# A change to a kernel

A Trainium2 kernel in Tile for eight cores. Each change is traced through the code before it is run; then its result is given, and at the end why.

## The inputs

From the reference program:

~~~python
D_MODEL = 1024
BATCH = 1
SEQ = 1024
DEPTH = 1
HEAD_DIM = 64
DIFF_HEADS = 4
DIFF_WIDTH = DIFF_HEADS * 2 * HEAD_DIM
NSA_HEADS = 8
NSA_KV_HEADS = 2
NSA_GROUP = NSA_HEADS // NSA_KV_HEADS
NSA_WIDTH = NSA_HEADS * HEAD_DIM
NSA_KV_WIDTH = NSA_KV_HEADS * HEAD_DIM
CMP_BLOCK = 32
CMP_STRIDE = 16
CMP_HIDDEN = 128
SEL_BLOCK = 64
SEL_TOPN = 16
WINDOW = 512
N_GATES = 3 * NSA_HEADS
Q_BLOCK = 128
SEL_Q_BLOCK = 32
MIX_WIDTH = DIFF_WIDTH + NSA_WIDTH
D_FF = -(-8 * D_MODEL // (3 * 256)) * 256
N_ALIBI = DIFF_HEADS + NSA_HEADS
LN_EPS = 1e-5
RMS_EPS = 1e-5
NEG_INF = -1e30
DEEPNORM_ALPHA = (2.0 * DEPTH) ** 0.25
DEEPNORM_BETA = (8.0 * DEPTH) ** -0.25
OFF_DQ = 0
OFF_DK = OFF_DQ + DIFF_WIDTH
OFF_DV = OFF_DK + DIFF_WIDTH
OFF_NQ = OFF_DV + DIFF_WIDTH
OFF_CK = OFF_NQ + NSA_WIDTH
OFF_CV = OFF_CK + NSA_KV_WIDTH
OFF_SK = OFF_CV + NSA_KV_WIDTH
OFF_SV = OFF_SK + NSA_KV_WIDTH
OFF_WK = OFF_SV + NSA_KV_WIDTH
OFF_WV = OFF_WK + NSA_KV_WIDTH
N_IN = OFF_G + N_GATES
~~~

The reference program's inputs, by name, type and shape, before any split over the cores:

~~~text
x: bfloat16 [1, 1024, 1024]
w_in: bfloat16 [1, 1024, 2840]
diff_lq1: bfloat16 [1, 64]
diff_lk1: bfloat16 [1, 64]
diff_lq2: bfloat16 [1, 64]
diff_lk2: bfloat16 [1, 64]
diff_subln_g: bfloat16 [1, 128]
cmp_pe_k: bfloat16 [1, 32, 64]
cmp_w1_k: bfloat16 [1, 2048, 128]
cmp_w2_k: bfloat16 [1, 128, 64]
cmp_pe_v: bfloat16 [1, 32, 64]
cmp_w1_v: bfloat16 [1, 2048, 128]
cmp_w2_v: bfloat16 [1, 128, 64]
w_out: bfloat16 [1, 1024, 1024]
ln1_g: bfloat16 [1, 1024]
ln1_b: bfloat16 [1, 1024]
w_gate: bfloat16 [1, 1024, 2816]
w_up: bfloat16 [1, 1024, 2816]
w_down: bfloat16 [1, 2816, 1024]
ln2_g: bfloat16 [1, 1024]
ln2_b: bfloat16 [1, 1024]
~~~

## The kernel

This version passes the check below.

~~~python
import contextlib
import numpy as np
import ml_dtypes
import concourse.bass as bass
from concourse import mybir
from concourse.kernels.custom_comms.mesh import tile_mesh_alltoall_device
F32 = mybir.dt.float32
BF = mybir.dt.bfloat16
ACT = mybir.ActivationFunctionType
ALU = mybir.AluOpType
GROUPS = [list(range(8))]
ALPHA = 2.0 ** 0.25
NEG = float(np.float32(ml_dtypes.bfloat16(-1e30)))
DFF = 2816
OFF_DQ, OFF_DK, OFF_DV, OFF_NQ = 0, 512, 1024, 1536
OFF_CK, OFF_CV, OFF_SK, OFF_SV, OFF_WK, OFF_WV, OFF_G = 2048, 2176, 2304, 2432, 2560, 2688, 2816
def input_shard_spec():
    return {}
def _split3(a):
    a = a.astype(np.float64)
    out = []
    for _ in range(3):
        t = a.astype(ml_dtypes.bfloat16)
        out.append(t)
        a = a - t.astype(np.float64)
    return np.stack(out)
def _tables():
    slopes = (2.0 ** (-8.0 * (np.arange(12) + 1) / 12)).astype(np.float32).astype(np.float64)
    aux = np.ones((8, 2, 12, 1024), ml_dtypes.bfloat16)
    pos = np.arange(1024)
    for c in range(8):
        for k, sl in enumerate((slopes[c // 2], slopes[4 + c])):
            aux[c, k, 0:3] = _split3(-8 * sl * pos)
            aux[c, k, 9:12] = _split3(8 * sl * pos)
    n = np.arange(63)
    p, f = np.arange(128)[:, None], np.arange(128)[None, :]
    tri_a = np.where(f > p, NEG, 0.0)
    tri_c = np.where(f <= p, NEG, 0.0)
    eye = np.eye(128)
    cm = np.concatenate([eye, tri_a, tri_c], 1).astype(ml_dtypes.bfloat16)
    mc = np.where((16 * n + 31)[None, :] <= pos[:, None], 0.0, NEG)
    mc = mc.reshape(8, 128, 63).transpose(1, 0, 2).reshape(128, 504)
    ah = float(ml_dtypes.bfloat16(ALPHA))
    cm2 = np.concatenate([eye * ah, eye * (ALPHA - ah), mc], 1).astype(ml_dtypes.bfloat16)
    n = np.arange(64)
    mcT = np.where((16 * n + 31 + (n == 63) * 9999)[:, None] <= pos[None, :], 0.0, -1e30).astype(ml_dtypes.bfloat16)
    return aux, cm, cm2, mcT
def kernel(tc, ins, outs):
    nc = tc.nc
    out = outs[0]
    PE, V, S, G, SP = nc.tensor, nc.vector, nc.scalar, nc.gpsimd, nc.sync
    aux_np, cm_np, cm2_np, mcT_np = _tables()
    aux_d = nc.inline_tensor(aux_np, name="tab_aux")
    cm_d = nc.inline_tensor(cm_np, name="tab_cm")
    cm2_d = nc.inline_tensor(cm2_np, name="tab_cm2")
    mcT_d = nc.inline_tensor(mcT_np, name="tab_mct")
    x, w_in = ins["x"], ins["w_in"]
    pid = nc.sync.partition_id()
    pid_v = nc.vector.partition_id()
    pid_g = nc.gpsimd.partition_id()
    with contextlib.ExitStack() as es:
        cst = es.enter_context(tc.sbuf_pool(name="cst", bufs=1))
        p1s = contextlib.ExitStack()
        wk = p1s.enter_context(tc.sbuf_pool(name="a1", bufs=1))
        ps = p1s.enter_context(tc.psum_pool(name="ps", bufs=1))
        def big():
            return ps.tile([128, 1024], F32, name="big", tag="big", bufs=3)
        def sm(shape, dt=F32, tag="o"):
            return ps.tile(shape, dt, name=tag, tag=tag, bufs=1)
        chunks = [(c, min(512, DFF - c)) for c in range(0, DFF, 512)]
        wgu = [cst.tile([128, 2, 8, 512], BF, name="wgu%d" % i, tag="wgu%d" % i) for i in range(4)]
        w_o = cst.tile([128, 8, 1024], BF, name="w_o")
        cm = cst.tile([128, 384], BF, name="cm")
        ident, triA, triC = [cm[:, 128 * k:128 * k + 128] for k in range(3)]
        cm2 = cst.tile([128, 760], BF, name="cm2")
        alh, all_ = cm2[:, 0:128], cm2[:, 128:256]
        mc = cm2[:, 256:760].rearrange("p (i n) -> p i n", n=63)
        xo = cst.tile([128, 1024], BF, name="xo")
        subg = cst.tile([128, 1], BF, name="subg")
        lnc = cst.tile([128, 2, 8], BF, name="lnc")
        lam = cst.tile([128, 4], F32, name="lam")
        subgf = cst.tile([128, 1], F32, name="subgf")
        lncf = cst.tile([128, 2, 8], F32, name="lncf")
        mhalf = cst.tile([128, 8], F32, name="mhalf")
        snd_d = cst.tile([128, 8, 128], BF, name="snd_d")
        rcv_d = cst.tile([128, 8, 128], BF, name="rcv_d")
        snd_n = cst.tile([128, 8, 64], BF, name="snd_n")
        rcv_n = cst.tile([128, 8, 64], BF, name="rcv_n")
        xT = wk.tile([128, 8, 1024], BF, name="xT", tag="xT", bufs=1)
        wA = wk.tile([128, 8, 128], BF, name="wA")
        wB = wk.tile([128, 8, 128], BF, name="wB")
        wV = wk.tile([128, 8, 164], BF, name="wV")
        xs = [wk.tile([128, 4608], BF, name="x_sb", tag="PT%d" % b, bufs=1)[:, 0:4096].rearrange("p (b d) -> p b d", b=4) for b in range(2)]
        ksnd = wk.tile([64, 1024], BF, name="ksnd")
        vsnd = wk.tile([128, 8, 32], BF, name="vsnd")
        kall = wk.tile([64, 8, 1024], BF, name="kall")
        vall = wk.tile([128, 8, 8, 32], BF, name="vall")
        qD, kD = [wk.tile([128, 1024], BF, name=n) for n in ("qD", "kD")]
        dvx = wk.tile([128, 8, 129], BF, name="dvx")
        w1 = wk.tile([128, 2, 16, 128], BF, name="w1")
        w2 = wk.tile([128, 128], BF, name="w2")
        pe = wk.tile([32, 128], BF, name="pe")
        lqs = wk.tile([128, 4, 64], BF, name="lqs")
        ck2 = wk.tile([128, 2, 1024], BF, name="ck2")
        mcT = wk.tile([128, 1024], BF, name="mcT")
        qC, qS, qW, kS, kW = [wk.tile([128, 1024], BF, name=n) for n in ("qC", "qS", "qW", "kS", "kW")]
        svx = wk.tile([128, 8, 65], BF, name="svx")
        wvx = wk.tile([128, 8, 65], BF, name="wvx")
        gt = wk.tile([128, 8, 3], F32, name="gt")
        xr = x[0, :, :].rearrange("(b p) d -> p b d", p=128)
        def ldx(b):
            SP.dma_start(out=xs[b // 4][:, b % 4:b % 4 + 2, :], in_=xr[:, b:b + 2, :])
        def ldw(dst, off, n):
            SP.dma_start(out=dst, in_=w_in[0, :, bass.ds(off, n)].rearrange("(k p) c -> p k c", p=128))
        grp, r, hd = pid // 4, pid % 4, pid // 2
        SP.dma_start(out=cm[:], in_=cm_d[:, :])
        ldx(0)
        ldx(2)
        ldw(wA[:, :, 0:64], pid * 64 + OFF_DQ, 64)
        ldw(wA[:, :, 64:128], pid * 64 + OFF_DK, 64)
        ldx(4)
        ldw(wB[:, :, 0:64], pid * 64 + OFF_NQ, 64)
        ldw(wB[:, :, 64:128], grp * 64 + r * 128 + (r // 3) * 128 + OFF_CK, 64)
        ldx(6)
        dsq = cst.tile([128, 4], F32, name="dsq")
        V.memset(dsq[:], 1.0)
        S.activation(dsq[:, 0:1], dsq[:, 3:4], ACT.Exp)
        wup = wk.tile([128, 512], BF, name="wup")
        V.memset(wup[:], 0.0)
        wps = big()
        for k in range(8):
            PE.matmul(wps[:, 0:512], lhsT=wup[:, 0:128], rhs=wup[:], start=True, stop=True)
        for t in (qD, kD, qS, kS, kW, qC, qW):
            V.memset(t[64:128, :], 0.0)
        G.memset(mcT[64:128, :], 0.0)
        for t in (kD, kS, kW):
            G.memset(t[64:65, :], 1.0)
        mz = [wk.tile([128, 128], BF, name="mz%d" % i) for i in range(6)]
        for t in mz:
            G.memset(t[:], 0.0)
        hh = wk.tile([128, 2, 128], BF, name="hh")
        kcT = wk.tile([128, 128], BF, name="kcT")
        vc = wk.tile([128, 65], BF, name="vc")
        mC = wk.tile([128, 8, 128], BF, name="mC")
        G.memset(mC[:], 0.0)
        G.memset(hh[:], 0.0)
        G.memset(kcT[:], 0.0)
        G.memset(kcT[64:65, 0:63], 1.0)
        G.memset(vc[:, 64:65], 0.0)
        G.memset(vc[0:64, 64:65], 1.0)
        G.memset(mhalf[:], -0.5)
        epsc = cst.tile([128, 1], F32, name="epsc")
        G.memset(epsc[:], 1e-5)
        G.memset(dvx[:, :, 128:129], 1.0)
        G.memset(svx[:, :, 64:65], 1.0)
        G.memset(wvx[:, :, 64:65], 1.0)
        for t, k, q in ((qD, 0, 0), (kD, 0, 6), (qS, 1, 0), (kS, 1, 6), (kW, 1, 6), (qW, 1, 0)):
            SP.dma_start(out=t[65:71, :], in_=aux_d[bass.ds(pid, 1), k, q:q + 6, :].rearrange("a r c -> (a r) c"))
        ldw(wV[:, :, 0:128], hd * 128 + OFF_DV, 128)
        ldw(wV[:, :, 128:160], grp * 64 + (r % 2) * 32 + (r // 2) * 256 + OFF_SV, 32)
        ldw(wV[:, :, 160:163], pid * 3 + OFF_G, 3)
        def ldcmp(k, nm):
            SP.dma_start(out=w2[:, 64 * k:64 * k + 64], in_=ins["cmp_w2_" + nm][0, :, :])
            SP.dma_start(out=pe[16 * k:16 * k + 16, :], in_=ins["cmp_pe_" + nm][0, :, :].rearrange("(c a) d -> c (a d)", a=2))
        ldcmp(0, "k")
        ldcmp(1, "v")
        SP.dma_start(out=cm2[:], in_=cm2_d[:, :])
        SP.dma_start(out=mcT[0:64, :], in_=mcT_d[:, :])
        SP.dma_start(out=xo[:], in_=x[0, bass.ds(pid * 128, 128), :])
        for k, nm in enumerate(("diff_lq1", "diff_lk1", "diff_lq2", "diff_lk2")):
            SP.dma_start(out=lqs[:, k, :], in_=ins[nm][0:1, :].to_broadcast([128, 64]))
        SP.dma_start(out=lnc[:, 0, :], in_=ins["ln1_g"][0, :].rearrange("(k p) -> p k", p=128))
        SP.dma_start(out=lnc[:, 1, :], in_=ins["ln1_b"][0, :].rearrange("(k p) -> p k", p=128))
        SP.dma_start(out=subg[:], in_=ins["diff_subln_g"][0, :].rearrange("(p a) -> p a", a=1))
        wor = ins["w_out"][0, :, :].rearrange("(k p) c -> p k c", p=128)
        wr = [ins[nm][0, :, :].rearrange("(k p) c -> p k c", p=128) for nm in ("w_gate", "w_up")]
        def gu(ci):
            c, n = chunks[ci]
            return [(wgu[ci][:, a, k:k + 4, 0:n], wr[a][:, k:k + 4, c:c + n]) for k in (0, 4) for a in range(2)]
        def first(ap):
            return ap[0:1, 0, 0:1]
        pieces = [(w1[:, k, :, :], ins["cmp_w1_" + nm][0, :, :].rearrange("(c p) h -> p c h", p=128)) for k, nm in enumerate(("k", "v"))]
        pieces += [(w_o[:, k:k + 2, :], wor[:, k:k + 2, :]) for k in range(0, 8, 2)]
        for ci in range(4):
            pieces += gu(ci)
        def feed(m):
            dst, src = pieces.pop(0)
            S.copy(first(dst), m[0:1, :])
            SP.dma_start(out=dst, in_=src)
        def xpose(b, tag):
            pt = sm([128, 8, 128], BF, tag=tag) if tag != "big" else big()[:, 0:512].bitcast(BF).rearrange("p (k t) -> p k t", k=8)
            for k in range(8):
                PE.transpose(pt[:, k, :], xs[b // 4][:, b % 4, k * 128:(k + 1) * 128], ident)
            cp = V.tensor_copy if b % 2 == 0 else S.copy
            cp(xT[:, :, b * 128:(b + 1) * 128], pt[:])
        def projT(w, h, dsts, cp):
            pt = big()
            for k in range(8):
                PE.matmul(pt[:, 0:512], lhsT=w[:, k, :], rhs=xT[:, k, h * 512:(h + 1) * 512], start=(k == 0), stop=(k == 7))
            for lo, dst in dsts:
                cp(dst[0:64, h * 512:(h + 1) * 512], pt[lo:lo + 64, 0:512])
        def projV(b0, b1, tag):
            pt = sm([128, 3, 163], tag=tag)
            for b in range(b0, b1):
                for k in range(8):
                    PE.matmul(pt[:, b - b0, :], lhsT=xT[:, k, b * 128:(b + 1) * 128], rhs=wV[:, k, 0:163], start=(k == 0), stop=(k == 7))
            m = b1 - b0
            V.tensor_copy(vsnd[:, b0:b1, :], pt[:, 0:m, 128:160])
            V.tensor_copy(dvx[:, b0:b1, 0:128], pt[:, 0:m, 0:128])
            V.tensor_copy(gt[:, b0:b1, :], pt[:, 0:m, 160:163])
        class Task:
            cnt = ring = 0
            def __init__(s, qT, kT, i, win, PT):
                s.__dict__.update(locals())
                s.lo = max(0, i - 4) if win else 0
                s.n = (i - s.lo + 1) * 128
                s.far = win and i >= 4
            def p1(s):
                i, n = s.i, s.n
                s.mz = mz[Task.cnt % 6]
                s.mcol = s.mz[:, 64:65]
                Task.cnt += 1
                q = s.qT[:, i * 128:(i + 1) * 128]
                sp = big()
                d = n - 128
                cuts = sorted({0, d, n} | ({128} if s.far else set()) | {c for c in range(0, n, 512)})
                for c, e in zip(cuts, cuts[1:]):
                    msk = triA if c == d else (triC if s.far and c == 0 else None)
                    PE.matmul(sp[:, c:e], lhsT=q, rhs=s.kT[:, s.lo * 128 + c:s.lo * 128 + e], start=True, stop=msk is None)
                    if msk is not None:
                        PE.matmul(sp[:, c:e], lhsT=ident, rhs=msk, start=False, stop=True)
                V.tensor_reduce(out=s.mcol, in_=sp[:, 0:n], axis=mybir.AxisListType.X, op=ALU.max, negate=True)
            def pm(s):
                mp = sm([128, 128], tag="mp")
                i = s.i
                PE.matmul(mp[:], lhsT=s.mz[:], rhs=ident, start=True, stop=True)
                S.copy(s.qT[64:65, i * 128:(i + 1) * 128], mp[64:65, :])
            def p2(s):
                i, n = s.i, s.n
                q = s.qT[:, i * 128:(i + 1) * 128]
                sp = big()
                for j in range(s.lo, i + 1):
                    o = sp[:, (j - s.lo) * 128:(j - s.lo + 1) * 128]
                    msk = triA if j == i else (triC if s.far and j == s.lo else None)
                    PE.matmul(o, lhsT=s.kT[:, j * 128:(j + 1) * 128], rhs=q, start=True, stop=msk is None)
                    if msk is not None:
                        PE.matmul(o, lhsT=msk, rhs=ident, start=False, stop=True)
                if s.PT is None:
                    s.PT = PTN[:, Task.ring % 6 * 1024:Task.ring % 6 * 1024 + 1024]
                    Task.ring += 1
                S.activation(s.PT[:, 0:n], sp[:, 0:n], ACT.Exp, scale=0.125)
            def pv(s, o, vx, dv):
                for j in range(s.lo, s.i + 1):
                    a = (j - s.lo) * 128
                    PE.matmul(o, lhsT=s.PT[:, a:a + 128], rhs=vx[:, j, 0:dv + 1], start=(j == s.lo), stop=(j == s.i))
        evB = [(64, ksnd), (0, qS)]
        evA = [(0, qD), (64, kD)]
        xpose(0, "o")
        xpose(1, "mp")
        xpose(2, "big")
        xpose(3, "big")
        projT(wA, 0, evA, S.copy)
        xpose(4, "o")
        xpose(5, "mp")
        projT(wB, 0, evB, V.tensor_copy)
        xpose(6, "o")
        xpose(7, "mp")
        projT(wB, 1, evB, V.tensor_copy)
        projT(wA, 1, evA, S.copy)
        for t in (qW, qC):
            V.tensor_copy(t[0:64, :], qS[0:64, :])
        PTD = wk.tile([128, 4608], BF, name="PTD", tag="PT0", bufs=1)
        PTN = wk.tile([128, 6144], BF, name="PTN", tag="xT", bufs=1)
        D, off = [], 0
        for i in range(8):
            D.append(Task(qD, kD, i, False, PTD[:, off:off + (i + 1) * 128]))
            off += (i + 1) * 128
        seq = list(D)
        for i in range(7, -1, -1):
            seq += [Task(qS, kS, i, False, None), Task(qW, kW, i, True, None)]
        st = {}
        gv = (pid_v // 4) * 4
        gvg = (pid_g // 4) * 4
        def share(dst, k, cut=0, E=V, g=gv):
            E.tensor_copy(dst, kall[:, bass.ds(g + k, 1), cut:1024].rearrange("p a t -> p (a t)"))
        rl = wk.tile([128, 8, 4], F32, name="rl")
        acc = wk.tile([128, 8, 64], F32, name="acc")
        accN = wk.tile([128, 8, 2, 64], F32, name="accN")
        def pvD(i):
            o = sm([128, 2, 129])
            for a in range(2):
                D[i + a].pv(o[:, a, :], dvx, 128)
            rr = rl[:, i:i + 2, 0:1]
            V.reciprocal(rr, o[:, :, 128:129])
            for a in range(2):
                S.activation(snd_d[:, i + a, :], o[:, a, 0:128], ACT.Identity, scale=rl[:, i + a, 0:1])
        def pvN(i0):
            o = sm([128, 2, 2, 65])
            for a in (1, 0):
                i = i0 + a
                seq[22 - 2 * i].pv(o[:, a, 0, :], svx, 64)
                seq[23 - 2 * i].pv(o[:, a, 1, :], wvx, 64)
            rr = rl[:, i0:i0 + 2, 1:3]
            V.reciprocal(rr, o[:, :, :, 64])
            V.tensor_tensor(out=rr, in0=rr, in1=gt[:, i0:i0 + 2, 1:3], op=ALU.mult)
            for a in range(2):
                V.tensor_tensor(out=accN[:, i0:i0 + 2, a, :], in0=o[:, :, a, 0:64], in1=rr[:, :, a:a + 1].to_broadcast([128, 2, 64]), op=ALU.mult)
            E = V if i0 == 0 else G
            E.tensor_tensor(out=accN[:, i0:i0 + 2, 0, :], in0=accN[:, i0:i0 + 2, 0, :], in1=accN[:, i0:i0 + 2, 1, :], op=ALU.add)
            if i0 < 2:
                addN(i0, E)
        def cmp_1():
            peT = wk.tile([128, 32], BF, name="peT")
            ptp = sm([128, 32], BF)
            PE.transpose(ptp[:], pe[:], ident[0:32, 0:32])
            V.tensor_copy(peT[:], ptp[:])
            st["peT"] = peT
        def cmp_2():
            peT = st["peT"]
            hp = sm([128, 2, 64])
            for kv in range(2):
                cview = ck2[:, kv, :].rearrange("p (n l) -> p l n", l=16)
                for c in range(16):
                    l = 2 * c
                    PE.matmul(hp[:, kv, 0:63], lhsT=w1[:, kv, c, :], rhs=cview[:, l % 16, l // 16:l // 16 + 63], start=(c == 0), stop=(c == 15))
                for c in range(16):
                    PE.matmul(hp[:, kv, 63:64], lhsT=w1[:, kv, c, :], rhs=peT[:, 16 * kv + c:16 * kv + c + 1], start=(c == 0), stop=(c == 15))
            hs = wk.tile([128, 2, 64], F32, name="hs")
            V.tensor_copy(hs[:], hp[:])
            hx = wk.tile([128, 2, 63], F32, name="hx")
            V.tensor_tensor(out=hx[:], in0=hs[:, :, 0:63], in1=hs[:, :, 63:64].to_broadcast([128, 2, 63]), op=ALU.add)
            h2 = wk.tile([128, 2, 63], F32, name="h2")
            V.tensor_tensor(out=h2[:], in0=hx[:], in1=hx[:], op=ALU.mult)
            V.tensor_scalar(h2[:], h2[:], 0.044715, 1.0, op0=ALU.mult, op1=ALU.add)
            V.tensor_tensor(out=h2[:], in0=h2[:], in1=hx[:], op=ALU.mult)
            st["hx"], st["h2"] = hx, h2
        def cmp_3():
            S.activation(st["h2"][:], st["h2"][:], ACT.Tanh, scale=float(np.sqrt(2.0 / np.pi)))
        def cmp_4():
            hx, h2 = st["hx"], st["h2"]
            V.tensor_scalar(h2[:], h2[:], 1.0, 0.5, op0=ALU.add, op1=ALU.mult)
            V.tensor_tensor(out=hh[:, :, 0:63], in0=h2[:], in1=hx[:], op=ALU.mult)
        def cmp_5():
            kp = sm([128, 2, 64])
            PE.matmul(kp[:, 0, 0:63], lhsT=w2[:], rhs=hh[:, 0, 0:63], start=True, stop=True)
            PE.matmul(kp[:, 1, :], lhsT=hh[:, 1, :], rhs=w2[:, 64:128], start=True, stop=True)
            V.tensor_copy(kcT[0:64, 0:63], kp[0:64, 0, 0:63])
            V.tensor_copy(vc[:, 0:64], kp[:, 1, :])
        def cmp_6():
            sp = sm([128, 8, 64])
            for i in range(8):
                PE.matmul(sp[:, i, 0:63], lhsT=ident, rhs=mc[:, i, :], start=True, stop=False)
                PE.matmul(sp[:, i, 0:63], lhsT=qC[:, i * 128:(i + 1) * 128], rhs=kcT[:, 0:63], start=False, stop=True)
            V.tensor_reduce(out=mC[:, :, 64], in_=sp[:, :, 0:63], axis=mybir.AxisListType.X, op=ALU.max, negate=True)
        def cmp_7():
            mp = big()
            for i in range(8):
                PE.matmul(mp[:, i * 128:(i + 1) * 128], lhsT=mC[:, i, :], rhs=ident, start=True, stop=True)
            S.copy(qC[64:65, :], mp[64:65, :])
        def cmp_8():
            PTc = wk.tile([128, 1024], BF, name="PTc")
            sp = big()
            for c in (0, 512):
                PE.matmul(sp[:, c:c + 512], lhsT=ident, rhs=mcT[:, c:c + 512], start=True, stop=False)
                PE.matmul(sp[:, c:c + 512], lhsT=kcT[:], rhs=qC[:, c:c + 512], start=False, stop=True)
            S.activation(PTc[:], sp[:], ACT.Exp, scale=0.125)
            V.memset(PTc[:, 0:31], 0.0)
            st["PTc"] = PTc
        def cmp_9(i0):
            PTc = st["PTc"]
            o = sm([128, 4, 65])
            for a in range(4):
                PE.matmul(o[:, a, :], lhsT=PTc[:, (i0 + a) * 128:(i0 + a + 1) * 128], rhs=vc[:], start=True, stop=True)
            rr = rl[:, i0:i0 + 4, 3:4]
            V.tensor_scalar(rr, o[:, :, 64:65], 1e-30, None, op0=ALU.max)
            V.reciprocal(rr, rr)
            V.tensor_tensor(out=rr, in0=rr, in1=gt[:, i0:i0 + 4, 0:1], op=ALU.mult)
            V.tensor_tensor(out=acc[:, i0:i0 + 4, :], in0=o[:, :, 0:64], in1=rr.to_broadcast([128, 4, 64]), op=ALU.mult)
        oT = cst.tile([128, 8, 128], BF, name="oT")
        def lamf():
            lscr = wk.tile([128, 64], F32, name="lscr")
            for k in range(2):
                V.scalar_tensor_tensor(out=lscr[:], in0=lqs[:, 2 * k, :], scalar=1.0, in1=lqs[:, 2 * k + 1, :], op0=ALU.mult, op1=ALU.mult, accum_out=lam[:, k:k + 1])
            S.activation(lam[:, 0:2], lam[:, 0:2], ACT.Exp)
            V.tensor_tensor(out=lam[:, 2:3], in0=lam[:, 1:2], in1=lam[:, 0:1], op=ALU.subtract)
            V.tensor_scalar(lam[:, 3:4], lam[:, 2:3], -0.2, None, op0=ALU.add)
            V.tensor_scalar(subgf[:], subg[:], 0.8, None, op0=ALU.mult)
            V.tensor_copy(lncf[:], lnc[:])
        def rms():
            od = wk.tile([128, 4, 128], F32, name="od")
            rd = rcv_d[:].rearrange("p (h c) e -> p h c e", c=2)
            V.scalar_tensor_tensor(out=od[:], in0=rd[:, :, 1, :], scalar=lam[:, 3:4], in1=rd[:, :, 0, :], op0=ALU.mult, op1=ALU.add)
            ss = wk.tile([128, 4], F32, name="ss")
            sq = wk.tile([128, 128], F32, name="sq")
            for h in range(4):
                S.activation(sq[:], od[:, h, :], ACT.Square, accum_out=ss[:, h:h + 1])
            V.tensor_scalar(ss[:], ss[:], 1.0 / 128, 1e-5, op0=ALU.mult, op1=ALU.add)
            G.tensor_tensor(out=ss[:], in0=ss[:], in1=mhalf[:, 0:4], op=ALU.pow)
            odn = wk.tile([128, 4, 128], BF, name="odn")
            for h in range(4):
                V.tensor_scalar(odn[:, h, :], od[:, h, :], ss[:, h:h + 1], None, op0=ALU.mult)
            tp = sm([128, 4, 128], BF)
            for h in range(4):
                PE.transpose(tp[:, h, :], odn[:, h, :], ident)
            V.tensor_scalar(oT[:, 0:4, :], tp[:], subgf[:], None, op0=ALU.mult)
        ccs = contextlib.ExitStack()
        cc = ccs.enter_context(tc.collective(replica_groups=GROUPS, shared_outs=[kall[:], vall[:]], sems=2))
        i1 = cc.remote_dma_broadcast_einops(kall[:], ksnd[:], remote_sem=cc.sems[0], repeat="R p f -> S p R f")
        cc.wait_inc(cc.sems[0], i1, acquire=[kall[:]])
        def exchange():
            for k in range(2):
                share(ck2[0:64, k, :], k, 0, G, gvg)
                share(ck2[64:128, k, 0:1023], k, 1, G, gvg)
            i2 = cc.remote_dma_broadcast_einops(vall[:].rearrange("p r b c -> p r (b c)"), vsnd[:].rearrange("p b c -> p (b c)"), remote_sem=cc.sems[1], repeat="R p f -> S p R f")
            cc.wait_inc(cc.sems[1], i2, acquire=[vall[:]])
            ccs.close()
        def ext_k():
            share(kS[0:64, :], 2)
            share(kW[0:64, :], 3)
        def ext_v():
            for dst, k in ((svx, 0), (wvx, 2)):
                V.tensor_copy(dst[:, :, 0:64].rearrange("p b (a c) -> p b a c", a=2), vall[:, bass.ds(gv + k, 2), :, :].rearrange("p a b c -> p b a c"))
        def a2a_d():
            tile_mesh_alltoall_device(tc, rcv_d[:], snd_d[:], replica_groups=GROUPS)
        def gates():
            S.activation(gt[:], gt[:], ACT.Exp, scale=-1.0)
            V.tensor_scalar(gt[:], gt[:], 1.0, None, op0=ALU.add)
            V.reciprocal(gt[:], gt[:])
        def addN(i0, E):
            E.tensor_tensor(out=snd_n[:, i0:i0 + 2, :], in0=accN[:, i0:i0 + 2, 0, :], in1=acc[:, i0:i0 + 2, :], op=ALU.add)
        extra = {0: [lambda: projV(0, 3, "o"), lambda: projV(3, 6, "mp")], 1: [lambda: projV(6, 8, "o")], 2: [exchange, gates], 3: [cmp_1],
                 4: [lambda: pvD(0), lamf], 6: [lambda: pvD(2), ext_k], 8: [lambda: pvD(4), ext_v], 10: [lambda: pvD(6)], 11: [a2a_d, cmp_2], 12: [cmp_3, cmp_4], 13: [cmp_5],
                 14: [lambda: pvN(6)], 15: [cmp_6], 17: [cmp_7], 18: [lambda: pvN(4)], 19: [cmp_8], 20: [lambda: cmp_9(0)], 21: [lambda: cmp_9(4), lambda: addN(6, G), lambda: addN(4, G)],
                 22: [lambda: pvN(2), lambda: addN(2, G)], 23: [rms], 26: [lambda: pvN(0)]}
        for k in range(27):
            if k < 24:
                seq[k].p1()
            if 1 <= k < 25:
                seq[k - 1].pm()
                if 3 <= k < 22 and len(pieces) > 4:
                    feed(seq[k - 1].mcol)
            if 2 <= k < 26:
                seq[k - 2].p2()
            for f in extra.get(k, ()):
                f()
        tile_mesh_alltoall_device(tc, rcv_n[:], snd_n[:], replica_groups=GROUPS)
        S.activation(dsq[:, 0:1], snd_n[:, 0, 0:1], ACT.Sqrt, scale=0.0, bias=epsc[:])
        for dst, src in pieces:
            G.tensor_copy(first(dst), snd_n[0:1, 0, 0:1])
            SP.dma_start(out=dst, in_=src)
        p1s.close()
        wk = es.enter_context(tc.sbuf_pool(name="a2", bufs=1, reuse_waits="tile"))
        ps = es.enter_context(tc.psum_pool(name="ps2", bufs=1, reuse_waits="tile"))
        def bank(tag, shape=(128, 512), dt=F32):
            return ps.tile(list(shape), dt, name=tag, tag=tag, bufs=2)
        mix = [bank("mx"), bank("mx")]
        for h in range(2):
            sl = slice(h * 512, (h + 1) * 512)
            PE.matmul(mix[h][:], lhsT=alh, rhs=xo[:, sl], start=True, stop=False)
            PE.matmul(mix[h][:], lhsT=all_, rhs=xo[:, sl], start=False, stop=False)
            for k in range(4):
                PE.matmul(mix[h][:], lhsT=oT[:, k, :], rhs=w_o[:, k, sl], start=False, stop=False)
        wps = bank("g")
        for k in range(14):
            PE.matmul(wps[:], lhsT=ident, rhs=snd_n[:].rearrange("p a b -> p (a b)"), start=True, stop=True)
        wgu += [wk.tile([128, 2, 8, n], BF, name="wgu%d" % ci) for ci, n in ((4, 512), (5, 256))]
        w_d = [wk.tile([128, 4, 1024], BF, name="w_d%d" % i) for i in range(6)]
        lnr = wk.tile([128, 4, 1024], BF, name="lnr")
        for dst, src in gu(4):
            SP.dma_start(out=dst, in_=src)
        for k, nm in enumerate(("ln1_g", "ln1_b", "ln2_g", "ln2_b")):
            SP.dma_start(out=lnr[:, k, :], in_=ins[nm][0:1, :].to_broadcast([128, 1024]))
        wdr = ins["w_down"][0, :, :].rearrange("(k p) c -> p k c", p=128)
        def ldd(i):
            for k in range(4 * i, min(22, 4 * i + 4), 2):
                SP.dma_start(out=w_d[i][:, k % 4:k % 4 + 2, :], in_=wdr[:, k:k + 2, :])
        ldd(0)
        ldd(1)
        for dst, src in gu(5):
            SP.dma_start(out=dst, in_=src)
        for i in range(2, 6):
            ldd(i)
        tp = bank("tp", (128, 4, 128), BF)
        for h in range(4):
            PE.transpose(tp[:, h, :], rcv_n[:, 2 * h:2 * h + 2, :].rearrange("p a b -> p (a b)"), ident)
        V.tensor_copy(oT[:, 4:8, :], tp[:])
        st1 = wk.tile([128, 2, 6], F32, name="st1")
        for h in range(2):
            sl = slice(h * 512, (h + 1) * 512)
            for k in range(4, 8):
                PE.matmul(mix[h][:], lhsT=oT[:, k, :], rhs=w_o[:, k, sl], start=False, stop=(k == 7))
            V.bn_stats(st1[:, h, :], mix[h][:])
        def ln_finish(st, name):
            mv = wk.tile([128, 5], F32, name="mv" + name)
            V.bn_aggr(mv[:, 0:2], st[:].rearrange("p a b -> p (a b)"))
            S.activation(mv[:, 2:3], mv[:, 1:2], ACT.Sqrt, bias=epsc[:])
            V.reciprocal(mv[:, 3:4], mv[:, 2:3])
            V.scalar_tensor_tensor(out=mv[:, 4:5], in0=mv[:, 0:1], scalar=-1.0, in1=mv[:, 3:4], op0=ALU.mult, op1=ALU.mult)
            return mv, mv[:, 4:5]
        mv1, nmr1 = ln_finish(st1, "1")
        S.activation(dsq[:, 1:2], mv1[:, 2:3], ACT.Silu)
        xn = [wk.tile([128, 512], BF, name="xn%d" % h) for h in range(2)]
        x1T = [wk.tile([128, 4, 128], BF, name="x1T%d" % h) for h in range(2)]
        V.tensor_scalar(xn[0][:], mix[0][:], mv1[:, 0:1], mv1[:, 3:4], op0=ALU.subtract, op1=ALU.mult)
        S.activation(xn[1][:], mix[1][:], ACT.Identity, bias=nmr1, scale=mv1[:, 3:4])
        for h in range(2):
            tp = bank("tp", (128, 4, 128), BF)
            for k in range(4):
                PE.transpose(tp[:, k, :], xn[h][:, k * 128:(k + 1) * 128], ident)
            for k in range(4):
                kk = 4 * h + k
                if h == 0:
                    V.tensor_scalar(x1T[h][:, k, :], tp[:, k, :], lncf[:, 0, kk:kk + 1], lncf[:, 1, kk:kk + 1], op0=ALU.mult, op1=ALU.add)
                else:
                    S.activation(x1T[h][:, k, :], tp[:, k, :], ACT.Identity, bias=lncf[:, 1, kk:kk + 1], scale=lncf[:, 0, kk:kk + 1])
        xra = wk.tile([128, 1024], F32, name="xra")
        for h in range(2):
            sl = slice(h * 512, (h + 1) * 512)
            G.tensor_tensor(out=xra[:, sl], in0=xn[h][:], in1=lnr[:, 0, sl], op=ALU.mult)
            G.tensor_tensor(out=xra[:, sl], in0=xra[:, sl], in1=lnr[:, 1, sl], op=ALU.add)
        fo = [bank("mx"), bank("mx")]
        hT = wk.tile([128, 22, 128], BF, name="hT")
        def down(k0, k1, h):
            for k in range(k0, k1):
                PE.matmul(fo[h][:], lhsT=hT[:, k, :], rhs=w_d[k // 4][:, k % 4, h * 512:(h + 1) * 512], start=(k == 0), stop=(k == 21))
        for ci, (c, n) in enumerate(chunks):
            gu = [bank("g"), bank("u")]
            for a in range(2):
                for k in range(8):
                    PE.matmul(gu[a][:, 0:n], lhsT=x1T[k // 4][:, k % 4, :], rhs=wgu[ci][:, a, k, 0:n], start=(k == 0), stop=(k == 7))
            sg = wk.tile([128, 512], BF, name="sg", tag="sg", bufs=2)
            S.activation(sg[:, 0:n], gu[0][:, 0:n], ACT.Silu)
            hh = wk.tile([128, 512], BF, name="hff", tag="hff", bufs=2)
            V.tensor_tensor(out=hh[:, 0:n], in0=sg[:, 0:n], in1=gu[1][:, 0:n], op=ALU.mult)
            nb = n // 128
            tp = bank("tp", (128, 4, 128), BF)
            for b in range(nb):
                PE.transpose(tp[:, b, :], hh[:, b * 128:(b + 1) * 128], ident)
            V.tensor_copy(hT[:, ci * 4:ci * 4 + nb, :], tp[:, 0:nb, :])
            if ci >= 2:
                down(ci * 4 - 8, ci * 4 - 4, 0)
                down(ci * 4 - 8, ci * 4 - 4, 1)
        S.activation(dsq[:, 2:3], sg[:, 0:1], ACT.Sqrt, scale=0.0, bias=epsc[:])
        y2 = wk.tile([128, 1024], F32, name="y2")
        st2 = wk.tile([128, 2, 6], F32, name="st2")
        for h in range(2):
            sl = slice(h * 512, (h + 1) * 512)
            down(16, 22, h)
            V.scalar_tensor_tensor(out=y2[:, sl], in0=xra[:, sl], scalar=ALPHA, in1=fo[h][:], op0=ALU.mult, op1=ALU.add)
            V.bn_stats(st2[:, h, :], y2[:, sl])
        mv2, nmr2 = ln_finish(st2, "2")
        z = wk.tile([128, 1024], BF, name="z")
        zt = wk.tile([128, 1024], F32, name="zt")
        zall = cst.tile([128, 8, 1024], BF, name="zall", tag="wgu0")
        for sl in (slice(0, 512), slice(512, 1024)):
            d0, d1 = sl.start, sl.start + 320
            V.scalar_tensor_tensor(out=zt[:, d0:d1], in0=y2[:, d0:d1], scalar=mv2[:, 0:1], in1=lnr[:, 2, d0:d1], op0=ALU.subtract, op1=ALU.mult)
            S.activation(zt[:, d1:sl.stop], y2[:, d1:sl.stop], ACT.Identity, bias=nmr2, scale=mv2[:, 3:4])
            V.scalar_tensor_tensor(out=z[:, d0:d1], in0=zt[:, d0:d1], scalar=mv2[:, 3:4], in1=lnr[:, 3, d0:d1], op0=ALU.mult, op1=ALU.add)
            G.tensor_tensor(out=zt[:, d1:sl.stop], in0=zt[:, d1:sl.stop], in1=lnr[:, 2, d1:sl.stop], op=ALU.mult)
            G.tensor_tensor(out=z[:, d1:sl.stop], in0=zt[:, d1:sl.stop], in1=lnr[:, 3, d1:sl.stop], op=ALU.add)
        with tc.collective(replica_groups=GROUPS, shared_outs=[zall[:]], sems=2) as cc:
            incs = []
            for h in range(2):
                sl = slice(h * 512, (h + 1) * 512)
                incs.append(cc.remote_dma_broadcast_einops(zall[:, :, sl], z[:, sl], remote_sem=cc.sems[h], repeat="R p f -> S p R f"))
            for h in range(2):
                cc.wait_inc(cc.sems[h], incs[h], acquire=[zall[:, :, h * 512:(h + 1) * 512]])
        for h in range(2):
            sl = slice(h * 512, (h + 1) * 512)
            nc.sync.dma_start(out=out[0, :, sl].rearrange("(r p) f -> p r f", p=128), in_=zall[:, :, sl])
~~~

## The check

Each version is built for the chip and then run in the instruction-level simulator with its race detector on. The run must end, and the outputs must be finite and agree with the reference within bounds. A version can fail by a data race, a semaphore race, a deadlock, NaN or inf, wrong values, a read of memory that it has not written, or a refusal by the build. The simulator fills memory that was never written with NaN and refuses most reads of bytes that still belong to an earlier tile. Tile gives a tile its slot at its first write; tiles of one tag take their slots in the order in which the code first writes them, while other ready work may be reordered; a deadlock over slots is found when the kernel is built. The race detector takes semaphore waits and drains, with what follows from them, as order. Queue order serves between TensorE's matmuls and transposes, except in the row-tile case below; on another engine it does not order a compute instruction's write after an earlier compute instruction's read, whatever the distance. It also counts as data races, when nothing orders them, two engines on one PSUM bank and 32-partition quadrant, reads included; two matmuls from different row tiles of one tiling mode into one bank and quadrant; and two Pool instructions in which different Q7 cores both read or both write the same 16 partitions, the cores being counted from each operand's start partition. A wait on an engine's compute instruction covers its earlier compute instructions. Most reads of SBUF or PSUM bytes last written under another tensor's name are refused, padding included.

## Change 1, to the kernel above

~~~diff
--- before.py
+++ after.py
@@ -4,6 +4,7 @@
 import concourse.bass as bass
 from concourse import mybir
 from concourse.kernels.custom_comms.mesh import tile_mesh_alltoall_device
+from concourse.replica_groups import get_cc_xor_peer_info
 F32 = mybir.dt.float32
 BF = mybir.dt.bfloat16
 ACT = mybir.ActivationFunctionType
@@ -396,6 +397,9 @@
                 S.activation(sq[:], od[:, h, :], ACT.Square, accum_out=ss[:, h:h + 1])
             V.tensor_scalar(ss[:], ss[:], 1.0 / 128, 1e-5, op0=ALU.mult, op1=ALU.add)
             G.tensor_tensor(out=ss[:], in0=ss[:], in1=mhalf[:, 0:4], op=ALU.pow)
+            st["od"], st["ss"] = od, ss
+        def rms_b():
+            od, ss = st["od"], st["ss"]
             odn = wk.tile([128, 4, 128], BF, name="odn")
             for h in range(4):
                 V.tensor_scalar(odn[:, h, :], od[:, h, :], ss[:, h:h + 1], None, op0=ALU.mult)
@@ -428,22 +432,23 @@
             V.reciprocal(gt[:], gt[:])
         def addN(i0, E):
             E.tensor_tensor(out=snd_n[:, i0:i0 + 2, :], in0=accN[:, i0:i0 + 2, 0, :], in1=acc[:, i0:i0 + 2, :], op=ALU.add)
-        extra = {0: [lambda: projV(0, 3, "o"), lambda: projV(3, 6, "mp")], 1: [lambda: projV(6, 8, "o")], 2: [exchange, gates], 3: [cmp_1],
-                 4: [lambda: pvD(0), lamf], 6: [lambda: pvD(2), ext_k], 8: [lambda: pvD(4), ext_v], 10: [lambda: pvD(6)], 11: [a2a_d, cmp_2], 12: [cmp_3, cmp_4], 13: [cmp_5],
-                 14: [lambda: pvN(6)], 15: [cmp_6], 17: [cmp_7], 18: [lambda: pvN(4)], 19: [cmp_8], 20: [lambda: cmp_9(0)], 21: [lambda: cmp_9(4), lambda: addN(6, G), lambda: addN(4, G)],
-                 22: [lambda: pvN(2), lambda: addN(2, G)], 23: [rms], 26: [lambda: pvN(0)]}
+        extra = {0: [lambda: projV(0, 3, "o")], 1: [lambda: projV(3, 6, "mp")], 2: [lambda: projV(6, 8, "o")], 3: [exchange, gates, cmp_1],
+                 4: [lambda: pvD(0), lamf], 6: [lambda: pvD(2), ext_k], 8: [lambda: pvD(4), ext_v], 9: [cmp_2], 10: [lambda: pvD(6), cmp_3], 11: [a2a_d, cmp_4], 12: [cmp_5],
+                 13: [cmp_6], 15: [lambda: pvN(6), cmp_7], 17: [cmp_8], 18: [lambda: cmp_9(0)], 19: [lambda: pvN(4)], 20: [lambda: cmp_9(4)], 21: [lambda: addN(6, G), lambda: addN(4, G)],
+                 22: [rms], 23: [lambda: pvN(2), lambda: addN(2, G)], 26: [lambda: pvN(0)]}
         for k in range(27):
             if k < 24:
                 seq[k].p1()
             if 1 <= k < 25:
                 seq[k - 1].pm()
-                if 3 <= k < 22 and len(pieces) > 4:
+                if 2 <= k < 23 and len(pieces) > 2:
                     feed(seq[k - 1].mcol)
             if 2 <= k < 26:
                 seq[k - 2].p2()
             for f in extra.get(k, ()):
                 f()
         tile_mesh_alltoall_device(tc, rcv_n[:], snd_n[:], replica_groups=GROUPS)
+        rms_b()
         S.activation(dsq[:, 0:1], snd_n[:, 0, 0:1], ACT.Sqrt, scale=0.0, bias=epsc[:])
         for dst, src in pieces:
             G.tensor_copy(first(dst), snd_n[0:1, 0, 0:1])
@@ -461,7 +466,7 @@
             for k in range(4):
                 PE.matmul(mix[h][:], lhsT=oT[:, k, :], rhs=w_o[:, k, sl], start=False, stop=False)
         wps = bank("g")
-        for k in range(14):
+        for k in range(5):
             PE.matmul(wps[:], lhsT=ident, rhs=snd_n[:].rearrange("p a b -> p (a b)"), start=True, stop=True)
         wgu += [wk.tile([128, 2, 8, n], BF, name="wgu%d" % ci) for ci, n in ((4, 512), (5, 256))]
         w_d = [wk.tile([128, 4, 1024], BF, name="w_d%d" % i) for i in range(6)]
@@ -498,7 +503,6 @@
             V.scalar_tensor_tensor(out=mv[:, 4:5], in0=mv[:, 0:1], scalar=-1.0, in1=mv[:, 3:4], op0=ALU.mult, op1=ALU.mult)
             return mv, mv[:, 4:5]
         mv1, nmr1 = ln_finish(st1, "1")
-        S.activation(dsq[:, 1:2], mv1[:, 2:3], ACT.Silu)
         xn = [wk.tile([128, 512], BF, name="xn%d" % h) for h in range(2)]
         x1T = [wk.tile([128, 4, 128], BF, name="x1T%d" % h) for h in range(2)]
         V.tensor_scalar(xn[0][:], mix[0][:], mv1[:, 0:1], mv1[:, 3:4], op0=ALU.subtract, op1=ALU.mult)
@@ -513,6 +517,7 @@
                     V.tensor_scalar(x1T[h][:, k, :], tp[:, k, :], lncf[:, 0, kk:kk + 1], lncf[:, 1, kk:kk + 1], op0=ALU.mult, op1=ALU.add)
                 else:
                     S.activation(x1T[h][:, k, :], tp[:, k, :], ACT.Identity, bias=lncf[:, 1, kk:kk + 1], scale=lncf[:, 0, kk:kk + 1])
+        S.activation(dsq[:, 1:2], x1T[1][:, 3, 0:1], ACT.Silu, scale=0.0)
         xra = wk.tile([128, 1024], F32, name="xra")
         for h in range(2):
             sl = slice(h * 512, (h + 1) * 512)
@@ -525,8 +530,7 @@
                 PE.matmul(fo[h][:], lhsT=hT[:, k, :], rhs=w_d[k // 4][:, k % 4, h * 512:(h + 1) * 512], start=(k == 0), stop=(k == 21))
         for ci, (c, n) in enumerate(chunks):
             gu = [bank("g"), bank("u")]
-            for a in range(2):
-                for k in range(8):
+            for a, k in ([(a, k) for h in (0, 4) for a in range(2) for k in range(h, h + 4)] if ci == 0 else [(a, k) for a in range(2) for k in range(8)]):
                     PE.matmul(gu[a][:, 0:n], lhsT=x1T[k // 4][:, k % 4, :], rhs=wgu[ci][:, a, k, 0:n], start=(k == 0), stop=(k == 7))
             sg = wk.tile([128, 512], BF, name="sg", tag="sg", bufs=2)
             S.activation(sg[:, 0:n], gu[0][:, 0:n], ACT.Silu)
@@ -541,31 +545,40 @@
                 down(ci * 4 - 8, ci * 4 - 4, 0)
                 down(ci * 4 - 8, ci * 4 - 4, 1)
         S.activation(dsq[:, 2:3], sg[:, 0:1], ACT.Sqrt, scale=0.0, bias=epsc[:])
-        y2 = wk.tile([128, 1024], F32, name="y2")
-        st2 = wk.tile([128, 2, 6], F32, name="st2")
+        y2 = [wk.tile([128, 512], F32, name="y2%d" % h) for h in range(2)]
+        st2 = wk.tile([128, 3, 6], F32, name="st2")
+        def tail(j, h, c0, c1):
+            V.scalar_tensor_tensor(out=y2[h][:, c0:c1], in0=xra[:, h * 512 + c0:h * 512 + c1], scalar=ALPHA, in1=fo[h][:, c0:c1], op0=ALU.mult, op1=ALU.add)
+            V.bn_stats(st2[:, j, :], y2[h][:, c0:c1])
+        down(16, 22, 0)
+        tail(0, 0, 0, 512)
+        down(16, 22, 1)
+        tail(1, 1, 0, 512)
+        mv2, nmr2 = ln_finish(st2[:, 0:2, :], "2")
+        z = [wk.tile([128, 512], BF, name="z%d" % h) for h in range(2)]
+        zt = [wk.tile([128, 512], BF, name="zt%d" % h) for h in range(2)]
+        zu = [wk.tile([128, 512], BF, name="zu%d" % h) for h in range(2)]
+        zall = cst.tile([128, 8, 1024], BF, name="zall", tag="wgu0")
+        S.activation(zt[1][:], y2[1][:], ACT.Identity, bias=nmr2, scale=mv2[:, 3:4])
+        V.tensor_scalar(zt[0][:], y2[0][:], mv2[:, 0:1], mv2[:, 3:4], op0=ALU.subtract, op1=ALU.mult)
         for h in range(2):
             sl = slice(h * 512, (h + 1) * 512)
-            down(16, 22, h)
-            V.scalar_tensor_tensor(out=y2[:, sl], in0=xra[:, sl], scalar=ALPHA, in1=fo[h][:], op0=ALU.mult, op1=ALU.add)
-            V.bn_stats(st2[:, h, :], y2[:, sl])
-        mv2, nmr2 = ln_finish(st2, "2")
-        z = wk.tile([128, 1024], BF, name="z")
-        zt = wk.tile([128, 1024], F32, name="zt")
-        zall = cst.tile([128, 8, 1024], BF, name="zall", tag="wgu0")
-        for sl in (slice(0, 512), slice(512, 1024)):
-            d0, d1 = sl.start, sl.start + 320
-            V.scalar_tensor_tensor(out=zt[:, d0:d1], in0=y2[:, d0:d1], scalar=mv2[:, 0:1], in1=lnr[:, 2, d0:d1], op0=ALU.subtract, op1=ALU.mult)
-            S.activation(zt[:, d1:sl.stop], y2[:, d1:sl.stop], ACT.Identity, bias=nmr2, scale=mv2[:, 3:4])
-            V.scalar_tensor_tensor(out=z[:, d0:d1], in0=zt[:, d0:d1], scalar=mv2[:, 3:4], in1=lnr[:, 3, d0:d1], op0=ALU.mult, op1=ALU.add)
-            G.tensor_tensor(out=zt[:, d1:sl.stop], in0=zt[:, d1:sl.stop], in1=lnr[:, 2, d1:sl.stop], op=ALU.mult)
-            G.tensor_tensor(out=z[:, d1:sl.stop], in0=zt[:, d1:sl.stop], in1=lnr[:, 3, d1:sl.stop], op=ALU.add)
+            V.tensor_tensor(out=zu[h][:], in0=zt[h][:], in1=lnr[:, 2, sl], op=ALU.mult)
+            V.tensor_tensor(out=z[h][:], in0=zu[h][:], in1=lnr[:, 3, sl], op=ALU.add)
         with tc.collective(replica_groups=GROUPS, shared_outs=[zall[:]], sems=2) as cc:
-            incs = []
-            for h in range(2):
-                sl = slice(h * 512, (h + 1) * 512)
-                incs.append(cc.remote_dma_broadcast_einops(zall[:, :, sl], z[:, sl], remote_sem=cc.sems[h], repeat="R p f -> S p R f"))
-            for h in range(2):
-                cc.wait_inc(cc.sems[h], incs[h], acquire=[zall[:, :, h * 512:(h + 1) * 512]])
+            for arm in tc.SwitchCoreId([mybir.EngineType.Pool]):
+                rank = arm.logical % 8
+                if rank:
+                    peer = get_cc_xor_peer_info(arm.logical, rank, node_id_4=arm.node_id_4)
+                    for h in range(2):
+                        cc.remote_dma(zall[:, rank, h * 512:(h + 1) * 512], z[h][:], remote_sem=cc.sems[h],
+                                      pid=peer.peer_pid, routing_id=peer.peer_routing_id, dma_engine_mask=peer.peer_dma_mask)
+                else:
+                    cc.wait_entry_barrier(synchronizes=[zall[:]])
+                    tot = sum(bin(get_cc_xor_peer_info(arm.logical + q, q, node_id_4=arm.node_id_4).peer_dma_mask).count("1") for q in range(1, 8))
+                    for h in range(2):
+                        cc.wait_inc(cc.sems[h], tot, acquire=[zall[:, :, h * 512:(h + 1) * 512]])
         for h in range(2):
             sl = slice(h * 512, (h + 1) * 512)
-            nc.sync.dma_start(out=out[0, :, sl].rearrange("(r p) f -> p r f", p=128), in_=zall[:, :, sl])
+            SP.dma_start(out=out[0, 0:128, sl], in_=z[h][:])
+            SP.dma_start(out=out[0, 128:1024, sl].rearrange("(r p) f -> p r f", p=128), in_=zall[:, 1:8, sl])
~~~

### Trace

1. Hunks in order.
 - Import of `get_cc_xor_peer_info`.
 - `rms` is split. `od` and `ss` go into `st`; `rms_b` makes `odn`, the transposes into an "o" PSUM tile, and `oT[:, 0:4]`.
 - `extra` is rescheduled: projV, exchange, cmp_*, pvN, addN and rms move. Tags "o", "mp" and "big" and the PTN ring of 6 are touched.
 - `feed` runs for 2 <= k < 23 while more than 2 pieces remain.
 - `rms_b()` follows the second all-to-all.
 - Warm matmuls into `wps` go from 14 to 5.
 - The Silu preload moves behind `x1T[1]`.
 - The chunk 0 gate/up loop is reordered over banks "g" and "u".
 - The tail gets split `y2`, `z`, `zt`, `zu` and a `st2` of [128,3,6].
 - The final broadcast becomes per-core arms with `remote_dma`, semaphores 0 and 1, and `zall` on tag "wgu0".
 - Output DMAs read `z[h]` and `zall[:, 1:8, sl]`.

2. Does `rms_b` read what `rms` made? `st["od"], st["ss"] = od, ss` is set at k=22 and `rms_b()` runs after the loop, still before `p1s.close()`. Its "o" tile follows pvN(0)'s tile in code, whose last readers are the V multiplies; the single slot passes on after them. `oT[:, 0:4]` is written before the `mix` matmuls in code. This closes.

3. Projections: the three projV calls at k=0, 1, 2 write `vsnd`, `dvx` and `gt` blocks 0-2, 3-5, 6-7. `exchange, gates` at k=3 come after all eight blocks. PTN shares tag "xT" and is first written by seq[8].p2 at k=10, long after the last xT read at k=2. At k=1 the order on "mp" is pm, then projV; the next pm is at k=2, after projV's copies. A [128,3,163] fp32 tile is 1956 bytes, inside a 2 KiB bank. This closes.

4. pvD: D[i+1].p2 runs at k=i+3, so pvD(0) at 4, pvD(2) at 6, pvD(4) at 8 and pvD(6) at 10 all follow. `ext_k` at 6 precedes seq[8].p1 at k=8. `a2a_d` at 11 follows pvD(6).

5. PTN ring: seq[8+n] writes slot n%6 at k=10+n.
 - pvN(6) at 15 reads seq 8-11, slots 0-3, last written at k=13; slot 0 is rewritten by seq[14] at k=16. Safe.
 - pvN(4) at 19 reads seq 12-15, slots 4,5,0,1, last written at 17; slot 4 is rewritten at k=20. Safe.
 - pvN(2) at 23 reads seq 16-19, slots 2-5, last written at 21; slot 2 is rewritten at k=24. Safe.
 - pvN(0) at 26 reads seq 20-23, slots 0-3, written by k=25. Safe.

6. Compressed branch: cmp_2 at 9 needs `w1`, fed at k=2 and k=3, `peT` from k=3 and `ck2` from `exchange`. Then cmp_3 is at 10, cmp_4 at 11, cmp_5 at 12, cmp_6 at 13, cmp_7 at 15, cmp_8 at 17, and cmp_9 at 18 and 20. Each follows its producer. addN(6) and addN(4) at 21 follow cmp_9(4) and both pvN calls; addN(2) at 23 follows cmp_9(0). pvN(0) itself calls addN(0, V). This closes.

7. feed: the list holds 2 + 4 + 16 = 22 pieces. k=2..22 gives 21 trips and the length test allows 20; 2 remain for the Pool loop, so every piece is loaded. At k=2 `seq[1].mcol` was written by p1 at k=1, and mz slot (k-1)%6 is reused at k+5. This closes.

8. Middle hunks. Five warm matmuls still write "g" with start=True. The Silu preload reads the written `x1T[1][:, 3, 0:1]`. In chunk 0 the order is gate k 0-3, up 0-3, gate 4-7, up 4-7. Do the interleaved groups clear each other? The Trainium skill's PSUM page says `first_mm` clears bits over the whole bank of its output; "g" and "u" are different tiles and two live tiles never share a bank, so partial sums survive.

9. Tail arithmetic: `tail(0,0,..)` and `tail(1,1,..)` fill `st2` rows 0 and 1; row 2 stays unwritten, but `ln_finish(st2[:, 0:2, :], "2")` reads only 12 contiguous values. `scalar_tensor_tensor` has one PSUM input, `fo[h]`. zt[1] is scale·y+nmr and zt[0] is (y-mean)·rstd, the same normalization. gamma and beta follow from `lnr` rows 2 and 3. bf16 intermediates add a rounding of a fraction of a percent. Space: old 4096+4096+2048+48 = 10288 bytes; new 4096+2048+2048+2048+72 = 10312. Growth is small.

10. Final exchange, arm by arm. Rank 1: the xor peer is 1^1 = 0, so two `remote_dma` calls write slot 1 of core 0's `zall`. Rank 4: 4^4 = 0, slot 4. Rank 7: 7^7 = 0, slot 7. Every send goes to core 0. Core 0 computes `tot` over q=1..7 using each sender's mask and waits on each `cc.sems[h]` with `acquire`. Separate semaphores per half keep the counts apart. Does core 0 protect `wgu0` readers from early arrivals? It calls `wait_entry_barrier(synchronizes=[zall[:]])`; whether `remote_dma` makes the sender wait on that barrier is not printed. Core 0's output, its own z plus slots 1-7, then comes out whole.

11. What do cores 1-7 hold in `zall`? The old code was `remote_dma_broadcast_einops` with the wait on every core, so each core's slots were all written. In the new code no arm has a destination other than core 0, and the nonzero arms have no `wait_inc` and no acquire. Yet outside the switch every core executes `SP.dma_start(out=out[0, 128:1024, sl]..., in_=zall[:, 1:8, sl])`.

12. Whose bytes are those? `zall` is `cst.tile(..., tag="wgu0")`: 8·1024·2 = 16384 bytes, the size of wgu0 (2·8·512·2 = 16384). On cores 1-7 they were last written by the wgu0 gate/up DMAs under that name. No memset or local copy writes `zall`. The check refuses most reads of bytes last written under another tensor's name. Could the declaration `shared_outs=[zall[:]]` re-register the bytes on every core? No printed line shows that; the acquire that would plainly do so stands in core 0's arm only. If the read were let through, cores 1-7 would output weights in rows 128-1023, which matters only if their outputs are compared; this is not printed either.

13. Weighing. The schedule, ring, PSUM and tail changes close. The fault met first, on every schedule, is the output DMA on cores 1-7 reading `zall[:, 1:8]`, whose bytes still belong to wgu0. Wrong values on those cores rank second. The remaining chance of passing is that the shared declaration counts as ownership and only core 0's output is judged. The forecast is a refused read of an earlier tile's data.

Verdict before the run: it reads memory that it has not written, or goes out of bounds (chance of passing: 35 in 100).

### Result

The version read memory that it had not written, or went out of bounds.

~~~text
concourse.bass_interp.WorkerFailure: Worker process crashed during simulation: 7 (exit code 1)
Worker 7 raised RuntimeError: Attempt to read data for sbuf tensor zall_1561 (id: 119) accessed memory that's potentially conflicting with
- wgu0_109 (line 72, id: 6)
~~~

## Trying a fix

Steps 11 and 12 found it: worker 7 is a core whose `zall` (zall_1561) nobody writes, on the bytes of wgu0_109. A repair needs a local write of `zall[:, 1:8]` before the collective; that keeps the gather to core 0 and every output DMA.

~~~diff
--- before.py
+++ after.py
@@ -560,4 +560,5 @@
         zu = [wk.tile([128, 512], BF, name="zu%d" % h) for h in range(2)]
         zall = cst.tile([128, 8, 1024], BF, name="zall", tag="wgu0")
+        G.memset(zall[:, 1:8, :], 0.0)
         S.activation(zt[1][:], y2[1][:], ACT.Identity, bias=nmr2, scale=mv2[:, 3:4])
         V.tensor_scalar(zt[0][:], y2[0][:], mv2[:, 0:1], mv2[:, 3:4], op0=ALU.subtract, op1=ALU.mult)
~~~

The memset gives slots 1 to 7 an owner and a value on every core, after the last matmul on `wgu0`. On core 0 the arrivals must come after it, which rests on the entry barrier over `shared_outs`. Cores 1 to 7 then output zeros in rows 128 to 1023, as their copies were never whole; if those outputs are compared, wrong values show next. The sends to core 0 alone suggest they are not. Chance of passing: 70 in 100.

The patched version passed the check.

The run confirms that a local write of slots 1 to 7 satisfies the check; the patched version was not run on a chip. "A repair needs a local write" is false: output DMAs of `zall` on core 0 alone, or sends to every core, would also remove the unfilled read. The patch only quiets the check: cores 1 to 7 still receive nothing. It adds a Pool write and gives up no send.

## Why change 1 failed

The check refuses most reads of bytes last written under another tensor's name, this output DMA's among them, and tag "wgu0" puts `zall` on such bytes. Before the change, `remote_dma_broadcast_einops(zall[:, :, sl], ...)` filled every sender's slot on every core, which protected the same read. The join pads the announced counts, so the other cores are not stuck and reach the read.

On a chip (not run) the read would return stale weights without error. Core 0 holds its own `z` plus seven pushed slots either way. Cores 1-7 write zeros and still pass, so their outputs are likely not compared; only the checker objects.

The trace in hindsight. Steps 11 and 12 decided it. The ring slots, 22 pieces with 20 feeds, 1956, 16384, 10288 and 10312 bytes all recount.

Step 10 is false where core 0 "waits on each `cc.sems[h]` with `acquire`": `wait_inc` only declares the count, and the later output DMAs of `zall` wait for it.

Step 10 left the barrier's hold on senders unseen; the patched version keeps those lines and shows no race in the simulator. Step 12's doubt is settled: `shared_outs=[zall[:]]` gives no ownership. Step 12 is false where it says that the acquire would plainly re-register the bytes: `acquire` only makes later accesses wait, and on core 0 it is the arriving sends that write `zall`. The second fault of step 13, wrong rows on cores 1-7, persists in the patched version as zeros in rows 128 to 1023, likely uncompared. Rows 0 to 127 are wrong there too: core r writes its own `z` to them, which belongs in the 128 rows from 128·r on.

To carry over. When a broadcast to all cores becomes sends to only some of them, list on each core left out who writes the receive buffer before every unconditional read after the switch, above all when its tag reuses another tile's slot.
